# A change to a kernel

A Trainium2 kernel in Tile for eight cores. Each change is traced through the code before it is run; then its result is given, and at the end why.

## The inputs

From the reference program:

~~~python
D_MODEL = 1024
BATCH = 1
SEQ = 1024
DEPTH = 1
DEC_BATCH = 1
DEC_SEQ = 512
PAST_LEN = 128
MIX_WIDTH = D_MODEL
MLA_HEADS = 8
QK_NOPE = 64
QK_ROPE = 32
V_HEAD = 64
MLA_WIDTH = MLA_HEADS * V_HEAD
Q_LORA = 256
KV_LORA = 256
FNET_GROUPS = 4
FNET_WIDTH = MIX_WIDTH - MLA_WIDTH
FNET_GROUP_DIM = FNET_WIDTH // FNET_GROUPS
IN_COLS = Q_LORA + KV_LORA + QK_ROPE + FNET_WIDTH
D_FF = 2816
CONV_W = 3
ROPE_THETA = 10000.0
RMS_EPS = 1e-6
Q_BLOCK = 128
ATTN_SCALE = 1.0 / math.sqrt(QK_NOPE + QK_ROPE)
kernel_name = "hybrid_mla_fnet_convffn_encoder"
_drawn_inputs = setup_float32
def setup_float32(seed: int = 0) -> dict:
    key = jax.random.key(0)
    ks = jax.random.split(key, 20)
    f32 = jnp.float32
    def nrm(k, shape, fan_in):
        return jax.random.normal(k, shape, f32) * (fan_in ** -0.5)
    def gain(k, dim):
        return 1.0 + 0.02 * jax.random.normal(k, (DEPTH, dim), f32)
    return {
        "x_prompt": jax.random.normal(ks[0], (BATCH, SEQ, D_MODEL), f32),
        "x_sample": jax.random.normal(ks[1], (DEC_BATCH, DEC_SEQ, D_MODEL), f32),
        "g_pre_mix": gain(ks[2], D_MODEL),
        "w_in": nrm(ks[3], (DEPTH, D_MODEL, IN_COLS), D_MODEL),
        "g_q": gain(ks[4], Q_LORA),
        "w_uq": nrm(ks[5], (DEPTH, Q_LORA, MLA_HEADS * (QK_NOPE + QK_ROPE)), Q_LORA),
        "g_kv": gain(ks[6], KV_LORA),
        "w_ukv": nrm(ks[7], (DEPTH, KV_LORA, MLA_HEADS * (QK_NOPE + V_HEAD)), KV_LORA),
        "w_fnet": nrm(ks[8], (DEPTH, FNET_GROUPS, FNET_GROUP_DIM, FNET_GROUP_DIM), FNET_GROUP_DIM),
        "w_out": nrm(ks[9], (DEPTH, MIX_WIDTH, D_MODEL), MIX_WIDTH),
        "g_post_mix": gain(ks[10], D_MODEL),
        "g_pre_ffn": gain(ks[11], D_MODEL),
        "w_gate": nrm(ks[12], (DEPTH, D_MODEL, D_FF), D_MODEL),
        "w_up": nrm(ks[13], (DEPTH, D_MODEL, D_FF), D_MODEL),
        "conv_w": nrm(ks[14], (DEPTH, CONV_W, D_FF), CONV_W),
        "conv_b": 0.01 * jax.random.normal(ks[15], (DEPTH, D_FF), f32),
        "w_down": nrm(ks[16], (DEPTH, D_FF, D_MODEL), D_FF),
        "g_post_ffn": gain(ks[17], D_MODEL),
    }
def setup_float32(seed=0):
    import zlib
    import numpy as np
    out = dict(_drawn_inputs(seed))
    spreads = {}
    factors = {'g_pre_mix': 3.33,
     'g_q': 8.0,
     'g_kv': 8.0,
     'g_post_mix': 3.536,
     'g_pre_ffn': 3.388,
     'conv_b': 22.834,
     'g_post_ffn': 17.762}
    for name, (base, spread) in spreads.items():
        noise = np.random.default_rng([zlib.crc32(name.encode()), seed]).standard_normal(out[name].shape)
        drawn = base * np.exp(spread * noise) if base else spread * noise
        out[name] = __import__('jax').numpy.asarray(drawn.astype(out[name].dtype))
    for name, factor in factors.items():
        out[name] = (out[name] * factor).astype(out[name].dtype)
    return out
def setup_inputs():
    return {k: jnp.asarray(v).astype(jnp.bfloat16) for k, v in setup_float32(0).items()}
~~~

## The kernel

This version passes the check below. Parts that the changes do not touch are left out, as marked.

~~~python
import math
import ml_dtypes
import numpy as np
import concourse.bass as bass
from concourse import mybir
BF = mybir.dt.bfloat16
FH = mybir.dt.float16
F32 = mybir.dt.float32
ALU = mybir.AluOpType
AF = mybir.ActivationFunctionType
AX = mybir.AxisListType
ALL = ("core_a", "core_b", "hbm")
GROUPS = [list(range(8))]
EPS = 1e-6
NF = 22
MSCALE = 256.0
def input_shard_spec():
    return {
        "x_prompt": (None, ALL, None),
        "x_sample": (None, ALL, None),
    }
def _tables():
# ... lines 23 to 51 left out
def kernel(tc, ins, outs):
# ... lines 53 to 60 left out
    V, S, G, T, Y = nc.vector, nc.scalar, nc.gpsimd, nc.tensor, nc.sync
    x_p, x_s = ins["x_prompt"][0], ins["x_sample"][0]
    w_in, w_out = ins["w_in"][0], ins["w_out"][0]
    SYNC = mybir.DependencyInfo(mybir.DependencyClass.Sync, mybir.DependencyReason.DATA)
    def after(a, b):
        tc.add_manual_dep(a.ins, b.ins.name, SYNC, reason="gate")
    PEE, ACE, DVE = mybir.EngineType.PE, mybir.EngineType.Activation, mybir.EngineType.DVE
    with (
        tc.sbuf_pool(name="keep", bufs=1) as keep,
        tc.psum_pool(name="ps", bufs=1) as pp,
    ):
        def b1(name):
            return pp.tile([128, 512], F32, name=name, tag="b1", bufs=3)
        def b2(name):
            return pp.tile([128, 1024], F32, name=name, tag="b2", bufs=2)
        def bo(name):
            return pp.tile([128, 512], F32, name=name, tag="po", bufs=1)
        xr = keep.tile([128, 3, 512], BF, name="xr")
        gT = keep.tile([128, 108], F32, name="gT")
        gpm2 = keep.tile([128, 512], BF, name="gpm2")
        gpf2 = keep.tile([128, 512], BF, name="gpf2")
        cs = keep.tile([128, 384], FH, name="cs")
        pr = keep.tile([128, 128], F32, name="pr")
        eps = keep.tile([128, 1], F32, name="eps")
        ident = cs[:, 0:128]
        T9 = keep.tile([128, 9, 192], FH, name="T9")
        fT = keep.tile([128, 4, 192], FH, name="fT")
        x1 = keep.tile([128, 3, 512], F32, name="x1")
        h2 = keep.tile([128, 8, 196], FH, name="h2")
        hsend = keep.tile([128, 32], FH, name="hsend")
        hall = keep.tile([128, 10, 32], FH, name="hall")
        act = keep.tile([128, NF, 194], BF, name="act")
        wo = keep.tile([128, 8, 1024], BF, name="wo")
        wup = keep.tile([128, 8, 2816], BF, name="wup")
        scr = keep.tile([128, 1024], BF, name="scr")
        st = keep.tile([128, 32], F32, name="st")
        wz = keep.tile([128, 512], BF, name="wz")
        def rstd(dst, ssq, n, p=128):
            S.activation(dst, ssq, AF.Ln, scale=1.0 / n, bias=eps[0:p, :])
            S.activation(dst, dst, AF.Exp, scale=-0.5)
        def warm(n):
            d = bo("warm")
            for _ in range(n):
                T.matmul(d[:], wz[:, 0:128], wz[:], start=True, stop=True)
        with tc.sbuf_pool(name="early", bufs=1) as ea:
            xp = ea.tile([128, 1024], BF, name="xp")
            xs = ea.tile([64, 1024], BF, name="xs")
            win = ea.tile([128, 8, 1056], BF, name="win")
            gr = ea.tile([108, 128], BF, name="gr")
            wkr = ea.tile([128, 8, 64], BF, name="wkr")
            hT = ea.tile([128, 8, 192], FH, name="hT")
            lat = ea.tile([128, 4, 192], FH, name="lat")
            src = ea.tile([128, 8, 512], FH, name="src")
            rall = ea.tile([128, 8, 512], FH, name="rall")
            ub = ea.tile([128, 768], FH, name="ub")
            uall = ea.tile([128, 8, 768], FH, name="uall")
            tpt = ea.tile([128, 8, 256], FH, name="tpt")
            tst = ea.tile([128, 8, 128], FH, name="tst")
            rpo = ea.tile([128, 192], FH, name="rpo")
            wqn = wup[:, 0:2, 2048:2816]
            wq = ea.tile([128, 2, 8, 128], BF, name="wq")
            wkv = ea.tile([128, 2, 8, 128], BF, name="wkv")
            wf = ea.tile([128, 4, 128], BF, name="wf")
            M12 = ea.tile([128, 2, 512], FH, name="M12")
            qs = ea.tile([128, 512], FH, name="qs")
            ks = ea.tile([128, 512], FH, name="ks")
            va = ea.tile([128, 12, 65], FH, name="va")
            ones = ea.tile([128, 128], BF, name="ones")
            asrc = ea.tile([64, 8, 192], FH, name="asrc")
            GH = ea.tile([128, 4, 384], FH, name="GH")
            sq = scr[:, 0:768].rearrange("p (a t) -> p a t", a=4)
            rsb = ea.tile([128, 2, 192], F32, name="rsb")
            xnp = ea.tile([128, 1024], FH, name="xnp")
            xns = ea.tile([64, 1024], FH, name="xns")
            idb = ea.tile([128, 128], BF, name="idb")
            gatet = ea.tile([128, 8], FH, name="gatet")
            rtk = ea.tile([128, 2, 192], FH, name="rtk")
            rtq = ea.tile([128, 8, 192], FH, name="rtq")
# ... lines 139 to 153 left out
            Y.dma_start(out=win[:, :, 256:544], in_=w3[:, :, 256:544])
            Y.dma_start(out=win[:, :, 0:256], in_=w3[:, :, 0:256])
            Y.dma_start(out=wkv[:].rearrange("p c h n -> p c (h n)"), in_=ins["w_ukv"][0].rearrange("(c p) n -> p c n", p=128))
            Y.dma_start(out=wqn, in_=ins["w_uq"][0].rearrange("(c p) n -> p c n", p=128))
# ... lines 158 to 160 left out
            Y.dma_start(out=wf[:], in_=ins["w_fnet"][0].rearrange("g l d -> l g d"))
            Y.dma_start(out=wo[:, 0:3, :], in_=w_out.rearrange("(k p) n -> p k n", p=128)[:, 0:3, :])
            two = lambda t, a, b: t[a:b, :].rearrange("p (u c) -> p u c", u=2)[:, :, 0:384].rearrange("p u (h t) -> p u h t", h=2)
            uh = lambda a: a.rearrange("p (u h) t -> p u h t", u=2)
            with tc.manual_schedule(engines={PEE, ACE, DVE}):
# ... lines 166 to 201 left out
                for c in range(2):
                    G.tensor_copy(wq[:, c, :, 0:96], wqv[:, c, :, :])
                    G.tensor_copy(wq[:, c, :, 96:112], wqv[:, c, :, 80:96])
                    G.tensor_copy(wq[:, c, :, 112:128], wqv[:, c, :, 64:80])
                lps = {}
                def lat_mm(w):
                    lps[w] = b2("pl")
                    for i in range(2):
                        for k in range(8):
                            T.matmul(lps[w][:, i * 192 : i * 192 + 192], win[:, k, (2 * w + i) * 128 : (2 * w + i) * 128 + 128],
                                     hT[:, k, :], start=k == 0, stop=k == 7)
                    S.activation(sq[:, 2 * w : 2 * w + 2, :], lps[w][:, 0:384].rearrange("p (i t) -> p i t", i=2), AF.Square)
                def lat_norm(w):
                    ms = bo("ms")
                    for i in range(2):
                        T.matmul(ms[:, 0:192], ones[:], sq[:, 2 * w + i, :], start=i == 0, stop=i == 1)
                    rstd(rsb[:, w, :], ms[:, 0:192], 1)
                    for i in range(2):
                        V.scalar_tensor_tensor(lat[:, 2 * w + i, :], lps[w][:, i * 192 : i * 192 + 192],
                                               gT[:, 8 + 2 * w + i : 9 + 2 * w + i], rsb[:, w, :], ALU.mult, ALU.mult)
                def k_mm(hh):
                    pkk = b2("pkk")
                    for h in range(4):
                        o = (h // 2) * 512 + (h % 2) * 192
                        for c in range(2):
                            T.matmul(pkk[0:64, o : o + 192], wkv[:, c, hh * 4 + h, 0:64], lat[:, 2 + c, :], start=c == 0, stop=c == 1)
                    S.activation(uh(src[0:64, hh * 4 : hh * 4 + 4, 192:384]), two(pkk, 0, 64), AF.Copy)
                lat_mm(1)
# ... lines 230 to 233 left out
                pk = b1("pkr")
                for k in range(8):
                    T.matmul(pk[64:128, 0:192], wkr[:, k, :], hT[:, k, :], start=k == 0, stop=k == 7)
                lat_norm(1)
# ... lines 238 to 240 left out
                lat_mm(0)
                k_mm(0)
                lat_norm(0)
                k_mm(1)
                pvp, pvs = b1("pvp"), b1("pvs")
                for c in range(2):
                    T.matmul(pvp[:].rearrange("p (h d) -> p h d", h=8), lat[:, 2 + c, 0:128], wkv[:, c, :, 64:128], start=c == 0, stop=c == 1)
                V.tensor_copy(src[:, :, 384:448], pvp[:].rearrange("p (h d) -> p h d", h=8))
                for hh in range(4):
                    pq = b2("pq")
                    for h in range(2):
                        for c in range(2):
                            T.matmul(pq[0:64, h * 192 : h * 192 + 192], wq[:, c, hh * 2 + h, 0:64], lat[:, c, :], start=c == 0, stop=c == 1)
                            T.matmul(pq[64:128, 512 + h * 192 : 704 + h * 192], wq[:, c, hh * 2 + h, 64:128], lat[:, c, :], start=c == 0, stop=c == 1)
# ... lines 255 to 261 left out
                    if hh == 0:
                        for c in range(2):
                            for h in range(2):
                                T.matmul(pvs[h * 64 : h * 64 + 64, :].rearrange("p (h d) -> p h d", h=8), lat[:, 2 + c, 128:192],
                                         wkv[:, c, :, 64:128], start=c == 0, stop=c == 1)
                    if hh == 2:
                        S.activation(src[:, :, 448:512], pvs[:].rearrange("p (h d) -> p h d", h=8), AF.Copy)
# ... lines 269 to 282 left out
                for i in range(2):
                    pm = b1("pm12")
                    T.matmul(pm[:], cs[:, 128 + i * 128 : 256 + i * 128], wf[:].rearrange("l g d -> l (g d)"), start=True, stop=True)
                    S.activation(M12[:, i, :], pm[:], AF.Copy)
# ... lines 287 to 301 left out
            after(Y.dma_start(out=wo[:, 3:8, :], in_=w_out.rearrange("(k p) n -> p k n", p=128)[:, 3:8, :]), gate1)
# ... lines 303 to 309 left out
            for c in range(4):
                after(Y.dma_start(out=wup[:, :, c * 256 : c * 256 + 256], in_=wup3[:, :, c * 256 : c * 256 + 256]), gate1)
            mx = ea.tile([128, 12], F32, name="mx")
            mh = ea.tile([128, 12], FH, name="mh")
            rc = ea.tile([128, 12], F32, name="rc")
            pTs, atk = {}, {}
            def pass1(ch, qt):
                j = ch * 4 + qt
                if ch < 2:
                    s1 = b2("s1")
                    for h in range(2):
                        T.matmul(s1[:, h * 512 : h * 512 + 512].rearrange("p (r t) -> p r t", r=4), rall[0:96, j, 0:128],
                                 rall[0:96, h * 4 : h * 4 + 4, 192:320], start=True, stop=True)
                else:
                    s1 = b1("s1s")
                    T.matmul(s1[:], qs[0:96, qt * 128 : qt * 128 + 128], ks[0:96, :], start=True, stop=True)
                V.reduce_max(mx[:, j : j + 1], s1[:], AX.X)
            def maxrow(ch):
                j = ch * 4
                V.tensor_scalar(mh[:, j : j + 4], mx[:, j : j + 4], -1.0 / MSCALE, None, ALU.mult)
                pr96 = bo("pr96")
                for qt in range(4):
                    T.matmul(pr96[96:97, qt * 128 : qt * 128 + 128], mh[:, j + qt : j + qt + 1], ident, start=True, stop=True, tile_position=(0, 96))
                if ch < 2:
                    S.activation(rall[96:97, 4 * ch : 4 * ch + 4, 0:128], pr96[96:97, :].rearrange("p (r t) -> p r t", r=4), AF.Copy)
                else:
                    S.activation(qs[96:97, :], pr96[96:97, :], AF.Copy)
            def pass2(ch, kt):
                if kt == 0:
                    pTs[ch] = ea.tile([128, 8, 512], FH, name="pT", bufs=2)
                pT = pTs[ch]
                s2 = b1("s2")
                if ch < 2:
                    T.matmul(s2[:].rearrange("p (r t) -> p r t", r=4), rall[0:97, kt, 192:320], rall[0:97, 4 * ch : 4 * ch + 4, 0:128],
                             start=True, stop=True)
                else:
                    T.matmul(s2[:], ks[0:97, kt * 128 : kt * 128 + 128], qs[0:97, :], start=True, stop=True)
                S.activation(pT[:, kt, :], s2[:], AF.Exp, scale=1.0 / math.sqrt(96.0))
            def pv(ch):
                kn = 8 if ch < 2 else 4
                po = bo("po")
                for qt in range(4):
                    for kt in range(kn):
                        T.matmul(po[:, qt * 65 : qt * 65 + 65], pTs[ch][:, kt, qt * 128 : qt * 128 + 128],
                                 va[:, (8 if ch == 2 else 0) + kt, :], start=kt == 0, stop=kt == kn - 1)
                pov = po[:, 0:260].rearrange("p (q d) -> p q d", d=65)
                rcv = rc[:, ch * 4 : ch * 4 + 4].unsqueeze(2)
                V.reciprocal(rcv, pov[:, :, 64:65])
                atk[ch] = ea.tile([128, 4, 64], FH, name="atk", bufs=2)
                V.tensor_tensor(atk[ch][:], pov[:, :, 0:64], rcv.to_broadcast([128, 4, 64]), ALU.mult)
            def tr(ch):
                pt = bo("pt")
                ptv = pt[0:64, 0:256].bitcast(FH)
                for qt in range(4):
                    T.transpose(ptv[:, qt * 128 : qt * 128 + 128], atk[ch][:, qt, :], ident)
                if ch < 2:
                    V.tensor_copy(asrc[:, 4 * ch : 4 * ch + 4, 0:128], ptv.rearrange("p (r t) -> p r t", r=4))
                else:
                    V.tensor_copy(asrc[:, :, 128:192], ptv.rearrange("p (r t) -> p r t", r=8))
            pgs = {}
            def fnet_a(g, part):
                if part == 0:
                    pgs[g] = b2("pg")
                v = pgs[g][:].rearrange("p (b c) -> p b c", b=2)[:, :, 0:384].rearrange("p b (a t) -> p b a t", a=2)
                if part < 2:
                    gg = g + 2 * part
                    for r in range(8):
                        T.matmul(v[:, part, :, 0:128], uall[:, r, gg * 128 : gg * 128 + 128], tpt[:, r, :].rearrange("p (a t) -> p a t", a=2),
                                 start=r == 0, stop=r == 7)
                else:
                    for r in range(8):
                        for h in range(2):
                            T.matmul(v[:, h, :, 128:192], uall[h * 64 : h * 64 + 64, r, 512 + g * 128 : 640 + g * 128],
                                     tst[h * 64 : h * 64 + 64, r, :].rearrange("p (a t) -> p a t", a=2), start=r == 0, stop=r == 7)
                    for h in range(2):
                        (V.tensor_copy if h else lambda o, i: S.activation(o, i, AF.Copy))(
                            GH[:, g + 2 * h, :], pgs[g][:, h * 512 : h * 512 + 384])
            def fnet_b(g2):
                pf = b1("pf")
                for gg in range(2):
                    g = g2 * 2 + gg
                    for i in range(2):
                        T.matmul(pf[:, gg * 192 : gg * 192 + 192], M12[:, i, g * 128 : g * 128 + 128], GH[:, g, i * 192 : i * 192 + 192],
                                 start=i == 0, stop=i == 1)
                V.tensor_copy(fT[:, 2 * g2 : 2 * g2 + 2, :], pf[:, 0:384].rearrange("p (a t) -> p a t", a=2))
            def a2a(c, d):
                with tc.collective(replica_groups=GROUPS, shared_outs=[T9[0:64, 1:9, c:d], T9[64:128, 0:8, c:d]], sems=1) as cc:
                    (rv,) = cc.sems
                    i1 = cc.remote_dma_broadcast_einops(T9[0:64, 1:9, c:d], asrc[:, :, c:d], remote_sem=rv, rearrange="R p S f -> S p R f")
                    i2 = cc.remote_dma_broadcast_einops(T9[64:128, 0:8, c:d], asrc[:, :, c:d], remote_sem=rv, rearrange="R p S f -> S p R f")
                    cc.wait_inc(rv, i1 + i2, acquire=[T9[:, :, c:d]])
            with tc.manual_schedule(engines={PEE, ACE, DVE}):
                for qt in range(4):
                    pass1(0, qt)
                pass1(1, 0)
                maxrow(0)
                pass1(1, 1)
                pass2(0, 0)
                pass2(0, 1)
                pass1(1, 2)
                pass2(0, 2)
                pass2(0, 3)
                pass1(1, 3)
                pass2(0, 4)
                pass2(0, 5)
                pass2(0, 6)
                maxrow(1)
                pass2(0, 7)
                pass1(2, 0)
                pass2(1, 0)
                pass2(1, 1)
                pass1(2, 1)
                pv(0)
                pass2(1, 2)
                pass1(2, 2)
                pass2(1, 3)
                fnet_a(0, 0)
                pass2(1, 4)
                pass1(2, 3)
                pass2(1, 5)
                tr(0)
                maxrow(2)
                pass2(1, 6)
                fnet_a(0, 1)
                pass2(1, 7)
                pass2(2, 0)
                fnet_a(0, 2)
                pass2(2, 1)
                pv(1)
                pass2(2, 2)
                pass2(2, 3)
                fnet_a(1, 0)
                tr(1)
                pv(2)
                fnet_a(1, 1)
                tr(2)
                fnet_a(1, 2)
                for g2 in range(2):
                    fnet_b(g2)
            a2a(0, 128)
            a2a(128, 192)
            gate2 = G.tensor_copy(gatet[:, 1:2], T9[:, 4, 128:129])
            for c in range(4, 11):
                after(Y.dma_start(out=wup[:, :, c * 256 : c * 256 + 256], in_=wup3[:, :, c * 256 : c * 256 + 256]), gate2)
            for h in range(2):
                after(Y.dma_start(out=gpf2[h * 64 : h * 64 + 64, :], in_=gf[0:1, h * 512 : h * 512 + 512].to_broadcast([64, 512])), gate2)
        with tc.sbuf_pool(name="late", bufs=1, reuse_waits="tile") as la:
            wga = la.tile([128, 8, 2816], BF, name="wga")
            wga3 = ins["w_gate"][0].rearrange("(k p) n -> p k n", p=128)
            for c in range(11):
                Y.dma_start(out=wga[:, :, c * 256 : c * 256 + 256], in_=wga3[:, :, c * 256 : c * 256 + 256])
            wd = la.tile([128, NF, 1024], BF, name="wd")
            wd3 = ins["w_down"][0].rearrange("(f p) n -> p f n", p=128)
            for f in range(0, NF, 2):
                Y.dma_start(out=wd[:, f : f + 2, :], in_=wd3[:, f : f + 2, :])
# ... lines 465 to 467 left out
            gpre = gT[:, 12:20]
            def sq_sum(src, c, p2):
                S.activation(scr[:, 0:512], src, AF.Square, accum_out=st[:, c : c + 1])
                T.matmul(p2, pr[:], st[:, c : c + 1], start=True, stop=True)
            def scale_by(src, gain, c, xres, dst, a=0, b=512):
                tmp = la.tile([128, 512], F32, name="tmp", bufs=2)
                V.scalar_tensor_tensor(tmp[:, a:b], src[:, a:b], st[:, c : c + 1], gain[:, a:b], ALU.mult, ALU.mult)
                V.tensor_tensor(dst[:, a:b], tmp[:, a:b], xres[:, a:b], ALU.add)
            pms, sbs, hns = {}, {}, {}
            def mix(g, k0, k1):
                if k0 == 0:
                    pms[g] = b1("pm")
                for k in range(k0, k1):
                    for h in range(2):
                        T.matmul(pms[g][h * 64 : h * 64 + 64, :], lh(k, g * 64, g * 64 + 64), wo[:, k, h * 512 : h * 512 + 512],
                                 start=k == 0, stop=k == 7)
            def sA(g):
                if g == 0:
                    sbs["a"] = bo("sba")
                sq_sum(pms[g][:], 2 + 4 * g, sbs["a"][:, g : g + 1])
            def rA(g):
                rstd(st[:, 3 + 4 * g : 4 + 4 * g], sbs["a"][:, g : g + 1], 1024)
            def resid(g):
                scale_by(pms[g][:], gpm2[:], 3 + 4 * g, xr[:, g, :], x1[:, g, :])
            def sB(g):
                sq_sum(x1[:, g, :], 4 + 4 * g, sbs["a"][:, 4 + g : 5 + g])
            def rB(g):
                rstd(st[:, 5 + 4 * g : 6 + 4 * g], sbs["a"][:, 4 + g : 5 + g], 1024)
            def hnorm(g):
                hns[g] = la.tile([128, 512], FH, name="hn", bufs=2)
                V.tensor_scalar(hns[g][:], x1[:, g, :], st[:, 5 + 4 * g : 6 + 4 * g], None, ALU.mult)
            def trans(g):
                if g == 0:
                    sbs["t"] = b2("sbt")
                tv = sbs["t"][:].bitcast(FH)[:, g * 512 : g * 512 + 512].rearrange("p (j h t) -> p j h t", j=4, h=2)
                for j in range(4):
                    T.transpose(tv[:, j].rearrange("p h t -> p (h t)"), hns[g][:, j * 128 : j * 128 + 128], ident)
                V.tensor_tensor(h2[:, :, H0[g] : H0[g] + 64].rearrange("p (h j) t -> p j h t", h=2), tv,
                                gpre.rearrange("p (h j) -> p j h", h=2).unsqueeze(3).to_broadcast([128, 4, 2, 64]), ALU.mult)
            pus2 = {}
            def up(g, f0, f1):
                for f in range(f0, f1):
                    if f % 8 == 0:
                        pus2[g] = b1("pu2")
                    for k in range(8):
                        T.matmul(pus2[g][:, (f % 8) * 64 : (f % 8) * 64 + 64], wup[:, k, f * 128 : f * 128 + 128], h2[:, k, H0[g] : H0[g] + 64],
                                 start=k == 0, stop=k == 7)
                    if f % 8 == 7 or f == NF - 1:
                        fa = f - f % 8
                        pus2["last"] = S.activation(act[:, fa : f + 1, A0[g] : A0[g] + 64], pus2[g][:, 0 : (f + 1 - fa) * 64].rearrange("p (f t) -> p f t", t=64), AF.Copy)
            with tc.manual_schedule(engines={PEE, ACE, DVE}):
                mix(0, 0, 8)
                mix(1, 0, 4)
                sA(0)
                rA(0)
                resid(0)
                mix(1, 4, 8)
                mix(2, 0, 3)
                sA(1)
                rA(1)
                mix(2, 3, 6)
                sB(0)
                rB(0)
                resid(1)
                hnorm(0)
                mix(2, 6, 8)
                sA(2)
                rA(2)
# ... lines 536 to 538 left out
                hnorm(1)
                resid(2)
                up(0, 0, 4)
                trans(1)
                sB(2)
                rB(2)
                up(0, 4, 8)
                hnorm(2)
                pl = S.preload_act_table_set("gelu_apprx_tanh_and_others")
                up(0, 8, 10)
                trans(2)
                up(0, 10, NF)
                up(1, 0, NF)
                up(2, 0, NF)
            hs = hsend[:].rearrange("p (k e) -> p k e", e=4)
# ... lines 554 to 567 left out
            def gate_a(f):
                pg2 = b1("pg2")
                for k in range(8):
                    T.matmul(pg2[:, 0:196], wga[:, k, f * 128 : f * 128 + 128], h2[:, k, :], start=k == 0, stop=k == 7)
                cv = cvs[f] = la.tile([128, 194], F32, name="cv", bufs=3)
                S.activation(cv[:], pg2[:, 1:195], AF.Identity, scale=cw(1, f), bias=cb(f))
                V.scalar_tensor_tensor(cv[:], pg2[:, 0:194], cw(0, f), cv[:], ALU.mult, ALU.add)
                V.scalar_tensor_tensor(cv[:], pg2[:, 2:196], cw(2, f), cv[:], ALU.mult, ALU.add)
            def gate_b(f):
                ge = la.tile([128, 194], BF, name="ge", bufs=3)
                S.activation(ge[:], cvs[f][:], AF.Gelu_apprx_tanh)
                V.tensor_tensor(act[:, f, :], ge[:], act[:, f, :], ALU.mult)
            with tc.manual_schedule(engines={PEE, ACE, DVE}):
# ... lines 581 to 586 left out
                for g in range(3):
                    pd = b2("pd")
                    for f in range(NF):
                        for h in range(2):
                            T.matmul(pd[h * 64 : h * 64 + 64, 0:512], act[:, f, A0[g] : A0[g] + 64], wd[:, f, h * 512 : h * 512 + 512],
                                     start=f == 0, stop=f == NF - 1)
                    yb = la.tile([128, 2, 256], BF, name="yb", bufs=3)
# ... lines 594 to 597 left out
                    for i in range(2):
                        scale_by(pd[:, 0:512], gpf2[:], c + 1, x1[:, g, :], yb[:].rearrange("p c n -> p (c n)"), i * 256, i * 256 + 256)
# ... lines 600 to 606 left out
~~~

## The check

Each version is built for the chip and then run in the instruction-level simulator with its race detector on. The run must end, and the outputs must be finite and agree with the reference within bounds. A version can fail by a data race, a semaphore race, a deadlock, NaN or inf, wrong values, a read of memory that it has not written, or a refusal by the build. The simulator fills memory that was never written with NaN and refuses most reads of bytes that still belong to an earlier tile. Tile gives a tile its slot at its first write; tiles of one tag take their slots in the order in which the code first writes them, while other ready work may be reordered; a deadlock over slots is found when the kernel is built. The race detector takes semaphore waits and drains, with what follows from them, as order. Queue order serves between TensorE's matmuls and transposes, except in the row-tile case below; on another engine it does not order a compute instruction's write after an earlier compute instruction's read, whatever the distance. It also counts as data races, when nothing orders them, two engines on one PSUM bank and 32-partition quadrant, reads included; two matmuls from different row tiles of one tiling mode into one bank and quadrant; and two Pool instructions in which different Q7 cores both read or both write the same 16 partitions, the cores being counted from each operand's start partition. A wait on an engine's compute instruction covers its earlier compute instructions. Most reads of SBUF or PSUM bytes last written under another tensor's name are refused, padding included.

## Change 1, to the kernel above

~~~diff
--- before.py
+++ after.py
@@ -118,7 +118,7 @@
             tst = ea.tile([128, 8, 128], FH, name="tst")
             rpo = ea.tile([128, 192], FH, name="rpo")
             wqn = wup[:, 0:2, 2048:2816]
-            wq = ea.tile([128, 2, 8, 128], BF, name="wq")
+            wqr = ea.tile([128, 2, 8, 64], BF, name="wqr")
             wkv = ea.tile([128, 2, 8, 128], BF, name="wkv")
             wf = ea.tile([128, 4, 128], BF, name="wf")
             M12 = ea.tile([128, 2, 512], FH, name="M12")
@@ -151,15 +151,12 @@
                     G.dma_start(out=rpo[64:128, 128:192], in_=d_rope[:, bass.ds(pid * 64, 64)])
             G.dma_start(out=gr[off : off + 66, :], in_=ins["conv_w"][0].rearrange("j (r c) -> (j r) c", c=128))
             offs["conv_w"] = off
-            Y.dma_start(out=win[:, :, 256:544], in_=w3[:, :, 256:544])
-            Y.dma_start(out=win[:, :, 0:256], in_=w3[:, :, 0:256])
+            Y.dma_start(out=win[:, :, 0:544], in_=w3[:, :, 0:544])
+            Y.dma_start(out=wqn, in_=ins["w_uq"][0].rearrange("(c p) n -> p c n", p=128))
             Y.dma_start(out=wkv[:].rearrange("p c h n -> p c (h n)"), in_=ins["w_ukv"][0].rearrange("(c p) n -> p c n", p=128))
-            Y.dma_start(out=wqn, in_=ins["w_uq"][0].rearrange("(c p) n -> p c n", p=128))
             Y.dma_start(out=win[:, :, 544:1056], in_=w3[:, :, 544:1056])
             Y.dma_start(out=tpt[:].rearrange("p r k -> p (r k)"), in_=d_tp[bass.ds(pid * 128, 128), :])
             Y.dma_start(out=tst[:].rearrange("p r k -> p (r k)"), in_=d_ts[bass.ds(pid * 128, 128), :])
-            Y.dma_start(out=wf[:], in_=ins["w_fnet"][0].rearrange("g l d -> l g d"))
-            Y.dma_start(out=wo[:, 0:3, :], in_=w_out.rearrange("(k p) n -> p k n", p=128)[:, 0:3, :])
             two = lambda t, a, b: t[a:b, :].rearrange("p (u c) -> p u c", u=2)[:, :, 0:384].rearrange("p u (h t) -> p u h t", h=2)
             uh = lambda a: a.rearrange("p (u h) t -> p u h t", u=2)
             with tc.manual_schedule(engines={PEE, ACE, DVE}):
@@ -200,17 +197,18 @@
                 G.tensor_copy(wkr[:, :, 48:64], win[:, :, 512:528])
                 wqv = wqn.rearrange("p c (h n) -> p c h n", h=8)
                 for c in range(2):
-                    G.tensor_copy(wq[:, c, :, 0:96], wqv[:, c, :, :])
-                    G.tensor_copy(wq[:, c, :, 96:112], wqv[:, c, :, 80:96])
-                    G.tensor_copy(wq[:, c, :, 112:128], wqv[:, c, :, 64:80])
+                    G.tensor_copy(wqr[:, c, :, 0:32], wqv[:, c, :, 64:96])
+                    G.tensor_copy(wqr[:, c, :, 32:48], wqv[:, c, :, 80:96])
+                    G.tensor_copy(wqr[:, c, :, 48:64], wqv[:, c, :, 64:80])
                 lps = {}
-                def lat_mm(w):
-                    lps[w] = b2("pl")
-                    for i in range(2):
-                        for k in range(8):
-                            T.matmul(lps[w][:, i * 192 : i * 192 + 192], win[:, k, (2 * w + i) * 128 : (2 * w + i) * 128 + 128],
-                                     hT[:, k, :], start=k == 0, stop=k == 7)
-                    S.activation(sq[:, 2 * w : 2 * w + 2, :], lps[w][:, 0:384].rearrange("p (i t) -> p i t", i=2), AF.Square)
+                def lat_mm(w, i):
+                    if i == 0:
+                        lps[w] = b2("pl")
+                    for k in range(8):
+                        T.matmul(lps[w][:, i * 192 : i * 192 + 192], win[:, k, (2 * w + i) * 128 : (2 * w + i) * 128 + 128],
+                                 hT[:, k, :], start=k == 0, stop=k == 7)
+                    if i == 1:
+                        S.activation(sq[:, 2 * w : 2 * w + 2, :], lps[w][:, 0:384].rearrange("p (i t) -> p i t", i=2), AF.Square)
                 def lat_norm(w):
                     ms = bo("ms")
                     for i in range(2):
@@ -226,32 +224,28 @@
                         for c in range(2):
                             T.matmul(pkk[0:64, o : o + 192], wkv[:, c, hh * 4 + h, 0:64], lat[:, 2 + c, :], start=c == 0, stop=c == 1)
                     S.activation(uh(src[0:64, hh * 4 : hh * 4 + 4, 192:384]), two(pkk, 0, 64), AF.Copy)
-                lat_mm(1)
                 gps1 = b1("gps1")
                 gps1b = gps1[:].bitcast(BF)
                 T.transpose(gps1b[:, 0:12], gr[0:12, :], idb[0:12, 0:12])
                 V.tensor_copy(gT[:, 8:12], gps1b[:, 8:12])
+                lat_mm(0, 0)
+                lat_mm(0, 1)
+                lat_mm(1, 0)
+                lat_norm(0)
+                lat_mm(1, 1)
                 pk = b1("pkr")
                 for k in range(8):
                     T.matmul(pk[64:128, 0:192], wkr[:, k, :], hT[:, k, :], start=k == 0, stop=k == 7)
-                lat_norm(1)
                 V.tensor_tensor(rtk[64:128, 0, :], pk[64:128, 0:192], rpo[64:128, :], ALU.mult)
                 V.tensor_tensor(rtk[64:96, 1, :], rtk[64:96, 0, :], rtk[96:128, 0, :], ALU.add)
                 G.tensor_copy(src[64:96, :, 192:384], rtk[64:96, 1, :].unsqueeze(1).to_broadcast([32, 8, 192]))
-                lat_mm(0)
-                k_mm(0)
-                lat_norm(0)
-                k_mm(1)
-                pvp, pvs = b1("pvp"), b1("pvs")
-                for c in range(2):
-                    T.matmul(pvp[:].rearrange("p (h d) -> p h d", h=8), lat[:, 2 + c, 0:128], wkv[:, c, :, 64:128], start=c == 0, stop=c == 1)
-                V.tensor_copy(src[:, :, 384:448], pvp[:].rearrange("p (h d) -> p h d", h=8))
-                for hh in range(4):
+                def q_mm(hh):
                     pq = b2("pq")
                     for h in range(2):
                         for c in range(2):
-                            T.matmul(pq[0:64, h * 192 : h * 192 + 192], wq[:, c, hh * 2 + h, 0:64], lat[:, c, :], start=c == 0, stop=c == 1)
-                            T.matmul(pq[64:128, 512 + h * 192 : 704 + h * 192], wq[:, c, hh * 2 + h, 64:128], lat[:, c, :], start=c == 0, stop=c == 1)
+                            hd = hh * 2 + h
+                            T.matmul(pq[0:64, h * 192 : h * 192 + 192], wqv[:, c, hd, 0:64], lat[:, c, :], start=c == 0, stop=c == 1)
+                            T.matmul(pq[64:128, 512 + h * 192 : 704 + h * 192], wqr[:, c, hd, :], lat[:, c, :], start=c == 0, stop=c == 1)
                     sl = slice(hh * 2, hh * 2 + 2)
                     S.activation(src[0:64, sl, 0:192], pq[0:64, 0:384].rearrange("p (h t) -> p h t", h=2), AF.Copy)
                     V.tensor_tensor(rtq[64:128, sl, :], pq[64:128, 512:896].rearrange("p (h t) -> p h t", h=2),
@@ -259,13 +253,22 @@
                     if hh % 2:
                         s4 = slice(hh * 2 - 2, hh * 2 + 2)
                         V.tensor_tensor(src[64:96, s4, 0:192], rtq[64:96, s4, :], rtq[96:128, s4, :], ALU.add)
-                    if hh == 0:
-                        for c in range(2):
-                            for h in range(2):
-                                T.matmul(pvs[h * 64 : h * 64 + 64, :].rearrange("p (h d) -> p h d", h=8), lat[:, 2 + c, 128:192],
-                                         wkv[:, c, :, 64:128], start=c == 0, stop=c == 1)
-                    if hh == 2:
-                        S.activation(src[:, :, 448:512], pvs[:].rearrange("p (h d) -> p h d", h=8), AF.Copy)
+                lat_norm(1)
+                q_mm(0)
+                pvp, pvs = b1("pvp"), b1("pvs")
+                for c in range(2):
+                    T.matmul(pvp[:].rearrange("p (h d) -> p h d", h=8), lat[:, 2 + c, 0:128], wkv[:, c, :, 64:128], start=c == 0, stop=c == 1)
+                k_mm(0)
+                for c in range(2):
+                    for h in range(2):
+                        T.matmul(pvs[h * 64 : h * 64 + 64, :].rearrange("p (h d) -> p h d", h=8), lat[:, 2 + c, 128:192],
+                                 wkv[:, c, :, 64:128], start=c == 0, stop=c == 1)
+                V.tensor_copy(src[:, :, 384:448], pvp[:].rearrange("p (h d) -> p h d", h=8))
+                q_mm(1)
+                S.activation(src[:, :, 448:512], pvs[:].rearrange("p (h d) -> p h d", h=8), AF.Copy)
+                q_mm(2)
+                k_mm(1)
+                q_mm(3)
                 pu = b1("pu")
                 pus = b1("pus")
                 for k in range(8):
@@ -280,10 +283,6 @@
                 gps2b = gps2[:].bitcast(BF)
                 T.transpose(gps2b[:, 0:108], gr[:], idb[0:108, 0:108])
                 V.tensor_copy(gT[:, 12:108], gps2b[:, 12:108])
-                for i in range(2):
-                    pm = b1("pm12")
-                    T.matmul(pm[:], cs[:, 128 + i * 128 : 256 + i * 128], wf[:].rearrange("l g d -> l (g d)"), start=True, stop=True)
-                    S.activation(M12[:, i, :], pm[:], AF.Copy)
                 warm(6)
             with tc.collective(replica_groups=GROUPS, shared_outs=[rall[:], uall[:]], sems=2) as cc:
                 ra, rb = cc.sems
@@ -299,7 +298,9 @@
                 cc.wait_inc(rb, i2, acquire=[uall[:]])
             gate1 = G.tensor_copy(gatet[:, 0:1], uall[:, 7, 0:1])
             wup3 = ins["w_up"][0].rearrange("(k p) n -> p k n", p=128)
-            after(Y.dma_start(out=wo[:, 3:8, :], in_=w_out.rearrange("(k p) n -> p k n", p=128)[:, 3:8, :]), gate1)
+            after(Y.dma_start(out=wf[:], in_=ins["w_fnet"][0].rearrange("g l d -> l g d")), gate1)
+            for k in range(2):
+                after(Y.dma_start(out=wo[:, 4 * k : 4 * k + 4, :], in_=w_out.rearrange("(k p) n -> p k n", p=128)[:, 4 * k : 4 * k + 4, :]), gate1)
             gm = ins["g_post_mix"]
             gf = ins["g_post_ffn"]
             after(Y.dma_start(out=pr[:], in_=d_pair[:, :]), gate1)
@@ -307,7 +308,7 @@
                 after(Y.dma_start(out=xr[h * 64 : h * 64 + 64, 0:2, :], in_=x_p[:, h * 512 : h * 512 + 512].rearrange("(g t) n -> t g n", t=64)), gate1)
                 after(Y.dma_start(out=xr[h * 64 : h * 64 + 64, 2, :], in_=x_s[:, h * 512 : h * 512 + 512]), gate1)
                 after(Y.dma_start(out=gpm2[h * 64 : h * 64 + 64, :], in_=gm[0:1, h * 512 : h * 512 + 512].to_broadcast([64, 512])), gate1)
-            for c in range(4):
+            for c in range(2):
                 after(Y.dma_start(out=wup[:, :, c * 256 : c * 256 + 256], in_=wup3[:, :, c * 256 : c * 256 + 256]), gate1)
             mx = ea.tile([128, 12], F32, name="mx")
             mh = ea.tile([128, 12], FH, name="mh")
@@ -324,9 +325,16 @@
                     s1 = b1("s1s")
                     T.matmul(s1[:], qs[0:96, qt * 128 : qt * 128 + 128], ks[0:96, :], start=True, stop=True)
                 V.reduce_max(mx[:, j : j + 1], s1[:], AX.X)
+            def m12():
+                for i in range(2):
+                    pm = b1("pm12")
+                    T.matmul(pm[:], cs[:, 128 + i * 128 : 256 + i * 128], wf[:].rearrange("l g d -> l (g d)"), start=True, stop=True)
+                    S.activation(M12[:, i, :], pm[:], AF.Copy)
+            def mhs(ch):
+                j = ch * 4
+                V.tensor_scalar(mh[:, j : j + 4], mx[:, j : j + 4], -1.0 / MSCALE, None, ALU.mult)
             def maxrow(ch):
                 j = ch * 4
-                V.tensor_scalar(mh[:, j : j + 4], mx[:, j : j + 4], -1.0 / MSCALE, None, ALU.mult)
                 pr96 = bo("pr96")
                 for qt in range(4):
                     T.matmul(pr96[96:97, qt * 128 : qt * 128 + 128], mh[:, j + qt : j + qt + 1], ident, start=True, stop=True, tile_position=(0, 96))
@@ -334,6 +342,16 @@
                     S.activation(rall[96:97, 4 * ch : 4 * ch + 4, 0:128], pr96[96:97, :].rearrange("p (r t) -> p r t", r=4), AF.Copy)
                 else:
                     S.activation(qs[96:97, :], pr96[96:97, :], AF.Copy)
+            s2s = {}
+            def pass2s_mm(i):
+                s2s[i] = b2("s2s")
+                for j in range(2):
+                    kt = 2 * i + j
+                    T.matmul(s2s[i][:, j * 512 : j * 512 + 512], ks[0:97, kt * 128 : kt * 128 + 128], qs[0:97, :], start=True, stop=True)
+            def pass2s_exp(i):
+                if i == 0:
+                    pTs[2] = ea.tile([128, 8, 512], FH, name="pT", bufs=2)
+                S.activation(pTs[2][:, 2 * i : 2 * i + 2, :].rearrange("p k q -> p (k q)"), s2s[i][:], AF.Exp, scale=1.0 / math.sqrt(96.0))
             def pass2(ch, kt):
                 if kt == 0:
                     pTs[ch] = ea.tile([128, 8, 512], FH, name="pT", bufs=2)
@@ -398,70 +416,6 @@
                     i1 = cc.remote_dma_broadcast_einops(T9[0:64, 1:9, c:d], asrc[:, :, c:d], remote_sem=rv, rearrange="R p S f -> S p R f")
                     i2 = cc.remote_dma_broadcast_einops(T9[64:128, 0:8, c:d], asrc[:, :, c:d], remote_sem=rv, rearrange="R p S f -> S p R f")
                     cc.wait_inc(rv, i1 + i2, acquire=[T9[:, :, c:d]])
-            with tc.manual_schedule(engines={PEE, ACE, DVE}):
-                for qt in range(4):
-                    pass1(0, qt)
-                pass1(1, 0)
-                maxrow(0)
-                pass1(1, 1)
-                pass2(0, 0)
-                pass2(0, 1)
-                pass1(1, 2)
-                pass2(0, 2)
-                pass2(0, 3)
-                pass1(1, 3)
-                pass2(0, 4)
-                pass2(0, 5)
-                pass2(0, 6)
-                maxrow(1)
-                pass2(0, 7)
-                pass1(2, 0)
-                pass2(1, 0)
-                pass2(1, 1)
-                pass1(2, 1)
-                pv(0)
-                pass2(1, 2)
-                pass1(2, 2)
-                pass2(1, 3)
-                fnet_a(0, 0)
-                pass2(1, 4)
-                pass1(2, 3)
-                pass2(1, 5)
-                tr(0)
-                maxrow(2)
-                pass2(1, 6)
-                fnet_a(0, 1)
-                pass2(1, 7)
-                pass2(2, 0)
-                fnet_a(0, 2)
-                pass2(2, 1)
-                pv(1)
-                pass2(2, 2)
-                pass2(2, 3)
-                fnet_a(1, 0)
-                tr(1)
-                pv(2)
-                fnet_a(1, 1)
-                tr(2)
-                fnet_a(1, 2)
-                for g2 in range(2):
-                    fnet_b(g2)
-            a2a(0, 128)
-            a2a(128, 192)
-            gate2 = G.tensor_copy(gatet[:, 1:2], T9[:, 4, 128:129])
-            for c in range(4, 11):
-                after(Y.dma_start(out=wup[:, :, c * 256 : c * 256 + 256], in_=wup3[:, :, c * 256 : c * 256 + 256]), gate2)
-            for h in range(2):
-                after(Y.dma_start(out=gpf2[h * 64 : h * 64 + 64, :], in_=gf[0:1, h * 512 : h * 512 + 512].to_broadcast([64, 512])), gate2)
-        with tc.sbuf_pool(name="late", bufs=1, reuse_waits="tile") as la:
-            wga = la.tile([128, 8, 2816], BF, name="wga")
-            wga3 = ins["w_gate"][0].rearrange("(k p) n -> p k n", p=128)
-            for c in range(11):
-                Y.dma_start(out=wga[:, :, c * 256 : c * 256 + 256], in_=wga3[:, :, c * 256 : c * 256 + 256])
-            wd = la.tile([128, NF, 1024], BF, name="wd")
-            wd3 = ins["w_down"][0].rearrange("(f p) n -> p f n", p=128)
-            for f in range(0, NF, 2):
-                Y.dma_start(out=wd[:, f : f + 2, :], in_=wd3[:, f : f + 2, :])
             lh = lambda k, a, b: T9[:, 2 * k + 1, a:b] if k < 4 else fT[:, k - 4, a:b]
             A0 = (0, 64, 130)
             H0 = (1, 65, 131)
@@ -470,7 +424,7 @@
                 S.activation(scr[:, 0:512], src, AF.Square, accum_out=st[:, c : c + 1])
                 T.matmul(p2, pr[:], st[:, c : c + 1], start=True, stop=True)
             def scale_by(src, gain, c, xres, dst, a=0, b=512):
-                tmp = la.tile([128, 512], F32, name="tmp", bufs=2)
+                tmp = ea.tile([128, 512], F32, name="tmp", bufs=2)
                 V.scalar_tensor_tensor(tmp[:, a:b], src[:, a:b], st[:, c : c + 1], gain[:, a:b], ALU.mult, ALU.mult)
                 V.tensor_tensor(dst[:, a:b], tmp[:, a:b], xres[:, a:b], ALU.add)
             pms, sbs, hns = {}, {}, {}
@@ -483,7 +437,8 @@
                                  start=k == 0, stop=k == 7)
             def sA(g):
                 if g == 0:
-                    sbs["a"] = bo("sba")
+                    sbs["t"] = b2("sbt")
+                    sbs["a"] = sbs["t"][:, 896:928]
                 sq_sum(pms[g][:], 2 + 4 * g, sbs["a"][:, g : g + 1])
             def rA(g):
                 rstd(st[:, 3 + 4 * g : 4 + 4 * g], sbs["a"][:, g : g + 1], 1024)
@@ -494,11 +449,9 @@
             def rB(g):
                 rstd(st[:, 5 + 4 * g : 6 + 4 * g], sbs["a"][:, 4 + g : 5 + g], 1024)
             def hnorm(g):
-                hns[g] = la.tile([128, 512], FH, name="hn", bufs=2)
+                hns[g] = ea.tile([128, 512], FH, name="hn", bufs=2)
                 V.tensor_scalar(hns[g][:], x1[:, g, :], st[:, 5 + 4 * g : 6 + 4 * g], None, ALU.mult)
             def trans(g):
-                if g == 0:
-                    sbs["t"] = b2("sbt")
                 tv = sbs["t"][:].bitcast(FH)[:, g * 512 : g * 512 + 512].rearrange("p (j h t) -> p j h t", j=4, h=2)
                 for j in range(4):
                     T.transpose(tv[:, j].rearrange("p h t -> p (h t)"), hns[g][:, j * 128 : j * 128 + 128], ident)
@@ -516,40 +469,119 @@
                         fa = f - f % 8
                         pus2["last"] = S.activation(act[:, fa : f + 1, A0[g] : A0[g] + 64], pus2[g][:, 0 : (f + 1 - fa) * 64].rearrange("p (f t) -> p f t", t=64), AF.Copy)
             with tc.manual_schedule(engines={PEE, ACE, DVE}):
+                pass1(0, 0)
+                pass1(0, 1)
+                warm(3)
+                pass1(0, 2)
+                warm(2)
+                pass1(0, 3)
+                warm(2)
+                mhs(0)
+                pass1(1, 0)
+                maxrow(0)
+                pass1(1, 1)
+                pass2(0, 0)
+                pass2(0, 1)
+                pass1(1, 2)
+                pass2(0, 2)
+                pass2(0, 3)
+                pass1(1, 3)
+                pass2(0, 4)
+                pass2(0, 5)
+                mhs(1)
+                pass1(2, 0)
+                pass2(0, 6)
+                maxrow(1)
+                pass2(0, 7)
+                pass1(2, 1)
+                pass2(1, 0)
+                pass2(1, 1)
+                pv(0)
+                pass2(1, 2)
+                pass1(2, 2)
+                pass2(1, 3)
+                pass1(2, 3)
+                pass2(1, 4)
+                mhs(2)
+                tr(0)
+                pass2(1, 5)
+                fnet_a(0, 0)
+                pass2(1, 6)
+                pass2(1, 7)
+                maxrow(2)
+                fnet_a(0, 1)
+                pv(1)
+                fnet_a(0, 2)
+                fnet_a(1, 0)
+                tr(1)
+                a2a(0, 128)
+                gate2 = G.tensor_copy(gatet[:, 1:2], T9[:, 4, 0:1])
+                wups = []
+                for c in range(2, 11):
+                    wups.append(Y.dma_start(out=wup[:, :, c * 256 : c * 256 + 256], in_=wup3[:, :, c * 256 : c * 256 + 256]))
+                    after(wups[-1], wups[-4] if len(wups) > 3 else gate2)
+                for h in range(2):
+                    after(Y.dma_start(out=gpf2[h * 64 : h * 64 + 64, :], in_=gf[0:1, h * 512 : h * 512 + 512].to_broadcast([64, 512])), wups[-2])
+                fnet_a(1, 1)
+                fnet_a(1, 2)
+                m12()
+                fnet_b(0)
+                fnet_b(1)
                 mix(0, 0, 8)
+                pass2s_mm(0)
                 mix(1, 0, 4)
                 sA(0)
                 rA(0)
+                pass2s_exp(0)
                 resid(0)
                 mix(1, 4, 8)
-                mix(2, 0, 3)
                 sA(1)
                 rA(1)
-                mix(2, 3, 6)
+                pass2s_mm(1)
                 sB(0)
                 rB(0)
+                pass2s_exp(1)
                 resid(1)
                 hnorm(0)
-                mix(2, 6, 8)
-                sA(2)
-                rA(2)
+                warm(2)
                 trans(0)
                 sB(1)
                 rB(1)
+                pv(2)
                 hnorm(1)
-                resid(2)
-                up(0, 0, 4)
+                up(0, 0, 3)
+                tr(2)
+                a2a(128, 192)
+                up(0, 3, 4)
                 trans(1)
-                sB(2)
-                rB(2)
                 up(0, 4, 8)
-                hnorm(2)
+                for f0, f1 in ((0, 8), (8, 16)):
+                    up(1, f0, f1)
+                    up(0, f0 + 8, min(f0 + 16, NF))
+                    if f0 == 0:
+                        mix(2, 0, 8)
+                        sA(2)
+                        rA(2)
+                        resid(2)
+                    else:
+                        sB(2)
+                        rB(2)
+                        hnorm(2)
                 pl = S.preload_act_table_set("gelu_apprx_tanh_and_others")
-                up(0, 8, 10)
                 trans(2)
-                up(0, 10, NF)
-                up(1, 0, NF)
+                up(1, 16, NF)
                 up(2, 0, NF)
+        with tc.sbuf_pool(name="late", bufs=1, reuse_waits="tile") as la:
+            wga = la.tile([128, 8, 2816], BF, name="wga")
+            wga3 = ins["w_gate"][0].rearrange("(k p) n -> p k n", p=128)
+            for c in range(11):
+                wups.append(Y.dma_start(out=wga[:, :, c * 256 : c * 256 + 256], in_=wga3[:, :, c * 256 : c * 256 + 256]))
+                after(wups[-1], wups[-4])
+            wd = la.tile([128, NF, 1024], BF, name="wd")
+            wd3 = ins["w_down"][0].rearrange("(f p) n -> p f n", p=128)
+            for f in range(0, NF, 2):
+                wups.append(Y.dma_start(out=wd[:, f : f + 2, :], in_=wd3[:, f : f + 2, :]))
+                after(wups[-1], wups[-4])
             hs = hsend[:].rearrange("p (k e) -> p k e", e=4)
             for e, c in enumerate((1, 128, 131, 194)):
                 G.tensor_copy(hs[:, :, e : e + 1], h2[:, :, c : c + 1])
@@ -576,7 +608,7 @@
             def gate_b(f):
                 ge = la.tile([128, 194], BF, name="ge", bufs=3)
                 S.activation(ge[:], cvs[f][:], AF.Gelu_apprx_tanh)
-                V.tensor_tensor(act[:, f, :], ge[:], act[:, f, :], ALU.mult)
+                G.tensor_tensor(act[:, f, :], ge[:], act[:, f, :], ALU.mult)
             with tc.manual_schedule(engines={PEE, ACE, DVE}):
                 for f in range(NF):
                     gate_a(f)
@@ -584,19 +616,26 @@
                         gate_b(f - 1)
                 gate_b(NF - 1)
                 S.preload_act_table_set("natural_log_exp_and_others")
-                for g in range(3):
-                    pd = b2("pd")
-                    for f in range(NF):
+                pds = {}
+                def down(g, f0, f1):
+                    if f0 == 0:
+                        pds[g] = b2("pd")
+                    for f in range(f0, f1):
                         for h in range(2):
-                            T.matmul(pd[h * 64 : h * 64 + 64, 0:512], act[:, f, A0[g] : A0[g] + 64], wd[:, f, h * 512 : h * 512 + 512],
+                            T.matmul(pds[g][h * 64 : h * 64 + 64, 0:512], act[:, f, A0[g] : A0[g] + 64], wd[:, f, h * 512 : h * 512 + 512],
                                      start=f == 0, stop=f == NF - 1)
+                def finish(g):
+                    pd = pds[g]
+                    tmp = la.tile([128, 512], F32, name="tmp", bufs=2)
                     yb = la.tile([128, 2, 256], BF, name="yb", bufs=3)
                     c = 14 + 2 * g
                     sq_sum(pd[:, 0:512], c, pd[:, 512:513])
                     rstd(st[:, c + 1 : c + 2], pd[:, 512:513], 1024)
                     ya = wup[:].rearrange("p k n -> p (k n)")[:, g * 4096 : g * 4096 + 4096].rearrange("p (c r n) -> p c r n", r=8, c=2)
                     for i in range(2):
-                        scale_by(pd[:, 0:512], gpf2[:], c + 1, x1[:, g, :], yb[:].rearrange("p c n -> p (c n)"), i * 256, i * 256 + 256)
+                        n = slice(i * 256, i * 256 + 256)
+                        V.scalar_tensor_tensor(tmp[:, n], pd[:, n], st[:, c + 1 : c + 2], gpf2[:, n], ALU.mult, ALU.mult)
+                        V.tensor_tensor(yb[:, i, :], tmp[:, n], x1[:, g, n], ALU.add)
                     with tc.collective(replica_groups=GROUPS, shared_outs=[ya], sems=2) as cc:
                         incs = [cc.remote_dma_broadcast_einops(ya[:, i], yb[:, i, :], remote_sem=cc.sems[i], repeat="R p f -> S p R f") for i in range(2)]
                         for i in range(2):
@@ -604,3 +643,11 @@
                             for h in range(2):
                                 a0 = h * 512 + i * 256
                                 Y.dma_start(out=(o0[g] if g < 2 else o1)[:, :, a0 : a0 + 256], in_=ya[h * 64 : h * 64 + 64, i])
+                down(0, 0, NF)
+                down(1, 0, 8)
+                finish(0)
+                down(1, 8, NF)
+                down(2, 0, 8)
+                finish(1)
+                down(2, 8, NF)
+                finish(2)
~~~

### Trace

1. Hunks in order.
   - `wq` (4096 B) becomes `wqr` (2048 B).
   - The `win` loads merge, `wqn` loads before `wkv`, and the `wf` and `wo` loads move behind `gate1`.
   - `lat_mm` splits by `i` and latent 0 goes first. `gps1` moves ahead; `q_mm`, `k_mm`, `pvp` and `pvs` are reordered (tags b1, b2, po).
   - `m12` moves into phase two. `mhs` is split from `maxrow`. `pass2s_*` use b2.
   - The attention and mix/up schedules merge inside pool `early`. `tmp` and `hn` move there, and the `sba` columns move into `sbt`.
   - The `wup`, `wga` and `wd` loads are chained through `wups`.
   - `gate_b` multiplies on GpSimd. The down phase splits into `down` and `finish`.

2. Does `wqr` hold what q needs? The old columns 64:96, 96:112 and 112:128 came from source columns 64:96, 80:96 and 64:80. The new 0:32, 32:48 and 48:64 take the same ones. The nope part reads `wqv[:, c, hd, 0:64]` straight from `wup`, loaded under that name. `wqr[:, c, hd, :]` is 64 wide and goes to `pq[64:128, ...]`, as before. Later loads into `wup` columns 2048:2816 (c = 8, 9, 10) must follow these matmuls. Both are accesses to tile `wup`, so Tile adds that wait.

3. Space. Is there room for 6144 B more (`tmp` 2×2048, `hn` 2×1024) less 2048?
   - `keep`: 3072+432+1024+1024+768+512+4+3456+1536+6144+3136+64+640+8536+16384+45056+2048+128+1024 = 94988.
   - `early`, from `xp` to `rtq` with the new `wqr`: 92584.
   - `mx`, `mh`, `rc`: 120. `pT`: 16384. `atk`: 1024. `tmp` and `hn`: 6144. Sum 116256.
   - Total 211244, plus about 120 B if small tiles round up to 32 B: near 211360.
   The Trainium skill (SBUF) leaves about 208 KiB, or 212992 B. Some 1.6 KiB remain, provided the left-out lines hold no further tiles. `late` is opened after `early` closes and is smaller in need.

4. First schedule, b2 with two slots: `pl`(0), `pl`(1), `pq`0, `pkk`0, `pq`1, `pq`2, `pkk`1, `pq`3. `pq`0 needs `pl`(0), last read in `lat_norm(0)`, queued before it. `pkk`0 needs `pl`(1), read by `lat_norm(1)`, also before it. Each later tile's predecessor by two is evacuated earlier in code order. On b1, `gps1`, `pkr`, `pvp` and `pvs` follow; `pvs` takes the slot of `gps1`, already copied to `gT`. `lat_norm(0)` reads `gT[:, 8:10]`, and that copy is now ahead of it. No wait points forward.

5. Second schedule, bo with one slot: each `warm`, `pr96`, `po` and `pt` is finished by its own function before the next. `sba` no longer holds this slot, which matters because `warm`, `pv(2)` and `tr(2)` now fall in the middle of the mix. For b2, after the last `s1` come `pg`0, `pg`1, `s2s`0, `sbt`, `s2s`1. `s2s`0 needs `pg`0, drained in `fnet_a(0, 2)`. `sbt` needs `pg`1, drained in `fnet_a(1, 2)`. `s2s`1 needs `s2s`0, read by `pass2s_exp(0)`, which precedes `pass2s_mm(1)`. `sbt` stays live to `trans(2)` with no further b2 request until the down phase.

6. b1 in the mix: `pm12` twice, `pf` twice, `pm`0, `pm`1, then `pu2`(0) at `up(0, 0, 3)`. With `pm`0 and `pm`1 live the third slot is free, and `resid(0)` and `resid(1)` precede `up`. In the loop the order is `pu2`(1) for f 0..7, `pu2`(0) for 8..15, `pm`2, then `pu2`(1) for 8..15. The last needs the first `pu2`(1), whose copy ran at f = 7. The final groups close at f = 21. The slot order is feasible.

7. Do the `sbt` uses collide? `trans(g)` takes FP16 columns g*512 to g*512+512, or fp32 columns 0:256, 256:512 and 512:768. The statistics sit in 896:928. Bank two carries `trans(2)` and the statistics. The skill's PSUM page says `first_mm` clears bits, not data, over the bank. Each statistic is a single `start=True, stop=True` matmul, so no sum is open to lose. PE writes against ACT and DVE reads in that bank belong to one tile, which Tile serialises by bank.

8. `pass2s`: `s2s[i]` holds key blocks 2i and 2i+1 in separate banks. The Exp reads 1024 columns into `pTs[2][:, 2i:2i+2]`, and `pv(2)` reads blocks 0..3, all written. The `pT` slot comes from `pTs[0]`, last read in `pv(0)`, earlier. Row 96 of `qs` is written by `maxrow(2)` and `mhs(2)` follows `pass1(2, 3)`. `mhs(0)` and `mhs(1)` also follow the four maxima they read. `atk[2]` takes the slot of `atk[0]`, read by `tr(0)`.

9. Exchange: `a2a(0, 128)` follows `tr(0)` and `tr(1)`, which fill all eight rows of `asrc[:, :, 0:128]`. `tr(2)` writes columns 128:192 while the first send may be reading 0:128; these bytes are disjoint. `gate2` reads row 4, column 0, present in both halves (1:9 and 0:8). `mix(0)` and `mix(1)` need columns 0:128 only. `mix(2)` comes after the second exchange. The PE stall on `mix(0)` waits for peers' `tr(1)`, which precedes it everywhere, so no cross-core cycle forms.

10. `wups` chain: c = 2, 3, 4 wait on `gate2`, c = 5 on the load for 2, and so on; `wga` and `wd` continue it. Every edge points backwards. `up` reads `wup` under the same name with Tile's own waits. `m12` reads `wf` after its load, and `fnet_b` follows `m12`. `wo` is loaded as 0:4 and 4:8, all eight rows.

11. Row tiles: `fnet_a(1, 2)` uses 64-row tiles, with h choosing bank 0 or 1, so the two row tiles never share a bank. Its new neighbours are `fnet_a(1, 1)`, which is full height, and `m12` in other banks. `gps1` now precedes `lat_mm(0, 0)`, but it sits in a b1 bank and `pl` in b2.

12. `G.tensor_tensor(act[:, f, :], ge[:], act[:, f, :], ALU.mult)`: all operands are SBUF, so GpSimd may touch them. All start at partition 0, so each Q7 core keeps its own 16 partitions. In-place elementwise use has equal patterns. `down` waits on this write through tile `act`; `ge`'s three slots are released by it.

13. Down phase: `pd`0, `pd`1, then `pd`2 at `down(2, 0, 8)`, after `finish(0)` has read `pd`0. `sq_sum` puts its statistic in the second bank of the same `pd`. `tmp` is now a `late` tile; the two halves are written before they are read. The gelu preload follows the last `rstd` of the mix, `rB(2)`; only Copy runs on ScalarE after it in that schedule, and the Ln/Exp preload stands before `finish(0)`.

14. No fault follows from the printed lines. The riskiest new arrangement is `sba` inside `sbt` with the longer `early` pool. The first is closed by `sbs["t"][:, 896:928]`, outside all transposes. The second is closed by the total in step 3, where halving `wq` is what makes it fit. The forecast is a pass, with the thin space margin as the main doubt.

Verdict before the run: it passes the check (chance of passing: 76 in 100).

### Result

The version passed the check.

## Why change 1 passed

A near version read memory that it had not written, or went out of bounds:

~~~text
concourse.bass_interp.WorkerFailure: Worker process crashed during simulation: 1 (exit code 1), 2 (exit code 1), 3 (exit code 1), 4 (exit code 1), 5 (exit code 1), 6 (exit code 1), 7 (exit code 1), 8 (exit code 1)
Worker 1 raised RuntimeError: Attempt to read data for sbuf tensor wup_122 (id: 21) accessed memory that's uninitialized
(The other workers' errors are in this exception's `raised`, and on stderr.)
~~~

From that version to this one:

~~~diff
--- before.py
+++ after.py
@@ -517,4 +517,10 @@
                 a2a(0, 128)
                 gate2 = G.tensor_copy(gatet[:, 1:2], T9[:, 4, 0:1])
+                wups = []
+                for c in range(2, 11):
+                    wups.append(Y.dma_start(out=wup[:, :, c * 256 : c * 256 + 256], in_=wup3[:, :, c * 256 : c * 256 + 256]))
+                    after(wups[-1], wups[-4] if len(wups) > 3 else gate2)
+                for h in range(2):
+                    after(Y.dma_start(out=gpf2[h * 64 : h * 64 + 64, :], in_=gf[0:1, h * 512 : h * 512 + 512].to_broadcast([64, 512])), wups[-2])
                 fnet_a(1, 1)
                 fnet_a(1, 2)
@@ -566,10 +572,4 @@
                 up(1, 16, NF)
                 up(2, 0, NF)
-            wups = []
-            for c in range(2, 11):
-                wups.append(Y.dma_start(out=wup[:, :, c * 256 : c * 256 + 256], in_=wup3[:, :, c * 256 : c * 256 + 256]))
-                after(wups[-1], wups[-4] if len(wups) > 3 else gate2)
-            for h in range(2):
-                after(Y.dma_start(out=gpf2[h * 64 : h * 64 + 64, :], in_=gf[0:1, h * 512 : h * 512 + 512].to_broadcast([64, 512])), wups[-2])
         with tc.sbuf_pool(name="late", bufs=1, reuse_waits="tile") as la:
             wga = la.tile([128, 8, 2816], BF, name="wga")
~~~

The weakest place is who fills `wup` before `up` reads it. Ahead of the merged schedule only `range(2)` remains of the gated loads, which covers columns 0:512. `wqn` adds columns 2048:2816, but for rows 0:2 alone. `up(0, 0, 3)` and `up(0, 3, 4)` read columns 0:512, so they are served. `up(0, 4, 8)` starts at f = 4 and reads columns 512:640, the chunk c = 2.

In the passing version the loop `for c in range(2, 11):` is written after `gate2` and before every `up` call. Tile therefore records each load as an earlier writer of `wup`, and the matmul waits for it. In the near version the same loop, with the same `after` gates, stood after `up(2, 0, NF)`. No earlier writer existed for columns 512:2048, so nothing could be waited for, and the loads became later writes. The message names `wup_122` as uninitialized. It does not name the instruction; the first such read is likely f = 4, k = 0.

The deciding rule is in the code and in Tile's dependency tracking: dependencies follow the access history in code order, and `after` cannot supply a writer that comes later. The kernel before the change was safe because its loops over c in 0:4 and 4:11 both preceded the mix schedule. What a chip would do with the near version is not run.

The trace in hindsight. The forecast was right. Step 10 came closest: it followed the `wups` chain and wrote that "`up` reads `wup` under the same name with Tile's own waits". It never tested that the loop is written before `up(0, 4, 8)`, the point on which the near version failed, and step 14 named other places as riskiest. The cause is thus only partly reached.

The sums in step 3 recount to 94988, 92584, 116256 and 211244. Its space total carried a proviso about left-out lines, and the b1 order in step 4 starts after left-out users. The pass settles both doubts, for the build and simulator only.

To carry over. When compute is merged ahead into an earlier schedule, check for each chunk of a weight buffer that its load is written before the first read of those columns; gates on the load do not help if the read is written first.
